# A change to a kernel

A Trainium2 kernel in Tile. Each change is traced through the code before it is run; then its result is given, and at the end why.

## The inputs

From the reference program:

~~~python
D_MODEL = 1024
BATCH = 1
SEQ = 512
DEPTH = 2
N_MIXERS = 2
EXPAND = 2
D_INNER = EXPAND * D_MODEL
M_HEADS = 4
M_HEAD_DIM = D_INNER // M_HEADS
CONV_WIDTH = 4
G_HEADS = 4
G_KEY_DIM = D_INNER // 2
G_KEY_HEAD = G_KEY_DIM // G_HEADS
G_VAL_HEAD = D_INNER // G_HEADS
G_GATE_RANK = 16
G_GATE_TAU = 16.0
G_IN_WIDTH = 2 * G_KEY_DIM + 2 * D_INNER + G_GATE_RANK
CHUNK = 64
NORM_EPS = 1e-6
N_MLSTM_LAYERS = (DEPTH + 1) // 2
N_GLA_LAYERS = DEPTH // 2
kernel_name = 'hybrid_mlstm_gla_sandwich'
_drawn_inputs = setup_inputs
def setup_inputs(seed: int = 0) -> dict:
    key = jax.random.key(seed)
    ks = jax.random.split(key, 24)
    nA, nB, E, D = N_MLSTM_LAYERS, N_GLA_LAYERS, D_INNER, D_MODEL
    def nrm(k, shape, scale=1.0):
        return jax.random.normal(k, shape, jnp.float32) * scale
    f_bias = jnp.linspace(3.0, 6.0, M_HEADS, dtype=jnp.float32)[None, :] + nrm(ks[10], (nA, M_HEADS), 0.1)
    i_bias = nrm(ks[11], (nA, M_HEADS), 0.1)
    return {
        'x': nrm(ks[0], (BATCH, SEQ, D)),
        'pre_norm_w': 1.0 + nrm(ks[1], (DEPTH, D), 0.02),
        'post_norm_w': 1.0 + nrm(ks[2], (DEPTH, D), 0.02),
        'm_w_in': nrm(ks[3], (nA, D, 2 * E), D ** -0.5),
        'm_conv_w': nrm(ks[4], (nA, CONV_WIDTH, E), CONV_WIDTH ** -0.5),
        'm_conv_b': nrm(ks[5], (nA, E), 0.02),
        'm_wq': nrm(ks[6], (nA, M_HEADS, M_HEAD_DIM, M_HEAD_DIM), M_HEAD_DIM ** -0.5),
        'm_wk': nrm(ks[7], (nA, M_HEADS, M_HEAD_DIM, M_HEAD_DIM), M_HEAD_DIM ** -0.5),
        'm_wv': nrm(ks[8], (nA, M_HEADS, M_HEAD_DIM, M_HEAD_DIM), M_HEAD_DIM ** -0.5),
        'm_w_gate': nrm(ks[9], (nA, 3 * E, 2 * M_HEADS), 0.1 * (3 * E) ** -0.5),
        'm_b_gate': jnp.concatenate([i_bias, f_bias], axis=-1),
        'm_norm_w': 1.0 + nrm(ks[12], (nA, E), 0.02),
        'm_skip': 1.0 + nrm(ks[13], (nA, E), 0.02),
        'm_w_out': nrm(ks[14], (nA, E, D), E ** -0.5),
        'g_w_in': nrm(ks[15], (nB, D, G_IN_WIDTH), D ** -0.5),
        'g_w_gate_up': nrm(ks[16], (nB, G_GATE_RANK, G_KEY_DIM), G_GATE_RANK ** -0.5),
        'g_b_gate': nrm(ks[17], (nB, G_KEY_DIM), 0.1),
        'g_norm_w': 1.0 + nrm(ks[18], (nB, E), 0.02),
        'g_w_out': nrm(ks[19], (nB, E, D), E ** -0.5),
    }
def setup_inputs(seed=0):
    import zlib
    import numpy as np
    out = dict(_drawn_inputs(seed))
    spreads = {}
    factors = {}
    for name, (base, spread) in spreads.items():
        noise = np.random.default_rng([zlib.crc32(name.encode()), seed]).standard_normal(out[name].shape)
        drawn = base * np.exp(spread * noise) if base else spread * noise
        out[name] = __import__('jax').numpy.asarray(drawn.astype(out[name].dtype))
    for name, factor in factors.items():
        out[name] = (out[name] * factor).astype(out[name].dtype)
    return out
~~~

## The kernel

This version passes the check below.

~~~python
from contextlib import ExitStack
import numpy as np
import concourse.bass as bass
import concourse.tile as tile
from concourse import mybir
from concourse._compat import with_exitstack
F32 = mybir.dt.float32
F32R = mybir.dt.float32r
I32 = mybir.dt.int32
AF = mybir.ActivationFunctionType
ALU = mybir.AluOpType
AX = mybir.AxisListType
P = 128
T = 512
D = 1024
E = 2048
KD = D // P
KE = E // P
NH = 4
HT = 4
EPS = 1e-6
NEG = -1.0e30
OFF = [0, 512, 896, 1152]
WID = [512, 384, 256, 128]
SW = 1280
PV_PRE = 0
PV_POST = 16
PV_CW = 32
PV_CB = 96
PV_MNW = 112
PV_SKIP = 128
PV_GB = 144
PV_GNW = 152
PV_BI = 168
PV_BF = 169
NPV = 170
MAX_HALF = 32.0
NT2 = 63
LA = 2
def exact_scores(nc, A, G, qraw, kraw, sq, masks, tmps, pss, mm, lvl_masks):
    for i in range(2):
        nc.sync.dma_start(masks[i], lvl_masks[i])
    e, sc = tmps
    for h in range(NH):
        nc.vector.memset(A[h], 0.0)
        for lv, half in enumerate([256, 128, 64, 32, 16, 8, 4, 2, 1, 0]):
            for i in range(2):
                g, q, k = (z[2 * h + i] for z in (G, qraw, kraw))
                if half == 0:
                    nc.vector.tensor_copy(sq[i], q)
                    nc.vector.tensor_copy(sq[2 + i], k)
                    continue
                gb = g.rearrange("p (b t) -> p b t", t=2 * half)
                nc.vector.tensor_sub(e.rearrange("p (b t) -> p b t", t=2 * half), gb,
                                     gb[:, :, half - 1:half].broadcast_to(list(gb.shape)))
                nc.scalar.activation(e, e, AF.Abs)
                nc.scalar.activation(e, e, AF.Exp, scale=-1.0 / 16)
                nc.vector.tensor_mul(sq[i], q, e)
                nc.vector.tensor_mul(sq[2 + i], k, e)
            if half >= P:
                for sb in range(4):
                    s0 = sb * P
                    if s0 % (2 * half) >= half:
                        continue
                    t0 = s0 - s0 % (2 * half) + half
                    ps = pss[sb % 2]
                    for i in range(2):
                        mm(ps[:, 0:half], sq[2 + i][:, s0:s0 + P], sq[i][:, t0:t0 + half], i == 0, i == 1)
                    a0 = OFF[sb] + t0 - s0
                    nc.scalar.mul(A[h][:, a0:a0 + half], ps[:, 0:half], 1.0 / 16)
                continue
            m = masks[(lv - 2) // 4][:, (lv - 2) % 4 * P:((lv - 2) % 4 + 1) * P]
            for sb in range(4):
                ps = pss[sb % 2]
                sl = slice(sb * P, (sb + 1) * P)
                for i in range(2):
                    mm(ps[:, 0:P], sq[2 + i][:, sl], sq[i][:, sl], i == 0, i == 1)
                nc.scalar.mul(sc[:, sl], ps[:, 0:P], 1.0 / 16)
                nc.vector.copy_predicated(A[h][:, OFF[sb]:OFF[sb] + P], m, sc[:, sl])
@with_exitstack
def tile_mlstm_gla(ctx, tc, xT, pvec, cst, wg, wgv, w_min, w_qk, w_v, w_mout,
                   w_gqk, w_gr, w_gu, w_gv, w_gz, w_gout, lvl_masks, outT):
    nc = tc.nc
    cp = ctx.enter_context(tc.tile_pool(name="cp", bufs=1))
    wp = ctx.enter_context(tc.tile_pool(name="wp", bufs=3))
    tp = ctx.enter_context(tc.tile_pool(name="tp", bufs=1))
    dp = ctx.enter_context(tc.tile_pool(name="dp", bufs=1, space=bass.MemoryType.DRAM))
    pp = ctx.enter_context(tc.tile_pool(name="pp", bufs=1, space=bass.MemoryType.PSUM))
    ctx.enter_context(tc.manual_schedule(engines={mybir.EngineType.PE, mybir.EngineType.Activation,
                                                  mybir.EngineType.DVE}))
    def t2(name, dt=F32):
        return tp.tile([P, T], dt, tag="t2", bufs=NT2, name=name)
    def t2s(name, n, dt=F32):
        return [t2(f"{name}{i}", dt) for i in range(n)]
    def t5(name, dt=F32):
        return tp.tile([P, SW], dt, tag="t5", bufs=7, name=name)
    def psum(name):
        return pp.tile([P, T], F32, tag="ps", bufs=8, name=name)
    def mm(out, lhsT, rhs, start, stop):
        nc.tensor.matmul(out, lhsT=lhsT, rhs=rhs, start=start, stop=stop)
    HALF = [slice(0, T // 2), slice(T // 2, T)]
    FULL = slice(0, T)
    table = [None]
    def use(name):
        if table[0] != name:
            nc.scalar.preload_act_table_set(name)
            table[0] = name
    LNEXP, SILU = "natural_log_exp_and_others", "silu_and_others"
    def split(hi, lo, src):
        nc.scalar.copy(hi, src)
        nc.vector.tensor_sub(lo, src, hi.bitcast(F32))
    jobs, laters, steps, spare = [], [], [], []
    def job(fn, *srcs, n=1, b=0, la=LA):
        jobs.append((fn, srcs, n, b, la))
    def later(k, fn):
        laters.append([k, fn])
    def load_raw(src):
        raw = wp.tile([P, 1024], F32, tag="raw", name="raw")
        nc.sync.dma_start(raw, src)
        return raw
    def split_chunk(raw, kind):
        if kind == "ring":
            hi = wp.tile([P, 1024], F32R, tag="whi", name="whi")
            lo = wp.tile([P, 1024], F32R, tag="wlo", name="wlo")
        elif kind == "keep":
            hi, lo = t5("khi", F32R)[:, 0:1024], t5("klo", F32R)[:, 0:1024]
        else:
            hi, lo = t2s("khi", 2, F32R), t2s("klo", 2, F32R)
            for i in range(2):
                split(hi[i], lo[i], raw[:, i * T:(i + 1) * T])
            return hi, lo
        split(hi, lo, raw)
        return [hi[:, 0:T], hi[:, T:]], [lo[:, 0:T], lo[:, T:]]
    def part(w, off, n):
        return w[off // T][:, off % T:off % T + n]
    def run_jobs():
        srcs = [x for j in jobs for x in j[1]]
        raws, ready, used = [], [], 0
        for fn, ss, n, b, la in jobs:
            used += len(ss)
            while len(ready) < min(used + la, len(srcs)):
                while len(raws) < min(len(ready) + 3, len(srcs)):
                    raws.append(load_raw(srcs[len(raws)][0]))
                i = len(ready)
                ready.append(split_chunk(raws[i], srcs[i][1]))
            due = [x for x in laters if x[0] <= 1]
            for x in laters:
                x[0] -= 1
            for x in due:
                laters.remove(x)
                x[1]()
            for _ in range(n):
                if steps:
                    steps.pop(0)()
            for _ in range(b):
                if spare:
                    spare.pop(0)()
            fn(*ready[used - len(ss):used])
        assert not steps and not laters and not spare
        jobs.clear()
    ring = lambda ap: (ap, "ring")
    keep = lambda ap: (ap, "keep")
    use(SILU)
    xt = t2s("x", KD)
    pv = cp.tile([P, NPV], F32, name="pv")
    nc.scalar.dma_start(pv, pvec)
    def col(i, rows=P):
        return pv[0:rows, i:i + 1]
    raw0 = [wp.tile([P, 1024], F32, tag="raw", name="raw") for _ in range(2)]
    cs = cp.tile([P, 4 * P + 20], F32, name="cs")
    def load_half(i, j):
        sl = slice(j * T, (j + 1) * T)
        nc.sync.dma_start(raw0[i][:, sl], w_min[i][:, sl])
    for k in range(KD):
        nc.sync.dma_start(xt[k], xT[k * P:(k + 1) * P])
        if k < 2:
            load_half(k, 0)
        elif k == 3:
            load_half(0, 1)
            load_half(1, 1)
    nc.sync.dma_start(cs, cst)
    ident = cs[:, 0:P]
    ones_f = cs[:, P:2 * P]
    selg = cs[:, 3 * P:4 * P]
    csr = cp.tile([P, 3 * P + 20], F32R, name="csr")
    ident_r = csr[:, 0:P]
    ones_r = csr[:, P:2 * P]
    mneg_r = csr[:, 2 * P:3 * P]
    sel_r = csr[:, 3 * P:3 * P + 20]
    epst = cp.tile([P, 1], F32, name="epst")
    nc.vector.memset(epst, EPS)
    tiny = cp.tile([P, 1], F32, name="tiny")
    nc.vector.memset(tiny, 1e-37)
    warm = t2("warm", F32R)
    nc.vector.memset(warm.bitcast(F32), 0.0)
    wps = psum("warm")
    for _ in range(9):
        mm(wps, warm[:, 0:P], warm, True, True)
    def rstd_of(acc, n, sl=FULL):
        ps = psum("ssq")[:, sl]
        mm(ps, ones_f, acc[:, sl], True, True)
        rs = t2("rs")
        use(LNEXP)
        nc.scalar.activation(rs[:, sl], ps, AF.Ln, bias=epst, scale=1.0 / n)
        nc.scalar.activation(rs[:, sl], rs[:, sl], AF.Exp, scale=-0.5)
        return rs
    def add_square(acc, src, sl=FULL, eng=nc.vector):
        sq = t2("sq")
        nc.scalar.square(sq[:, sl], src)
        if acc is None:
            return sq
        eng.tensor_add(acc[:, sl], acc[:, sl], sq[:, sl])
        return acc
    def proj(ps, chunk, rhi, rlo, start=True, stop=True, sl=FULL):
        whi, wlo = chunk
        n = len(rhi)
        for k in range(n):
            wh, wl = part(whi, k * P, P), part(wlo, k * P, P)
            mm(ps, wh, rhi[k][:, sl], start and k == 0, False)
            mm(ps, wh, rlo[k][:, sl], False, False)
            mm(ps, wl, rhi[k][:, sl], False, stop and k == n - 1)
    def natural(pss, chunk, base, lhi, llo, total):
        whi, wlo = chunk
        for kk in range(2):
            k = base + kk
            wh, wl = whi[kk], wlo[kk]
            for st in range(4):
                tb = slice(st * P, (st + 1) * P)
                mm(pss[st], lhi[k][:, tb], wh, k == 0, False)
                mm(pss[st], lhi[k][:, tb], wl, False, False)
                mm(pss[st], llo[k][:, tb], wh, False, k == total - 1)
    ghi, glo = t2s("ghi", KD, F32R), t2s("glo", KD, F32R)
    first = []
    fps = [psum(f"u0{i}") for i in range(2)]
    def first_mm(i, k):
        (whi, wlo), ps = first[i], fps[i]
        wh, wl = part(whi, k * P, P), part(wlo, k * P, P)
        mm(ps, wh, ghi[k], k == 0, False)
        mm(ps, wh, glo[k], False, False)
        mm(ps, wl, ghi[k], False, k == KD - 1)
    def split_half(raw, hl, i):
        sl = slice(i * T, (i + 1) * T)
        split(hl[0][:, sl], hl[1][:, sl], raw[:, sl])
    wfirst = [[wp.tile([P, 1024], F32R, tag=t, name=t) for t in ("whi", "wlo")] for _ in range(2)]
    first = [[[w[:, 0:T], w[:, T:]] for w in hl] for hl in wfirst]
    for k in range(KD):
        nc.scalar.activation(ghi[k], xt[k], AF.Identity, scale=col(PV_PRE + k))
        nc.vector.scalar_tensor_tensor(glo[k], xt[k], col(PV_PRE + k), ghi[k].bitcast(F32),
                                       op0=ALU.mult, op1=ALU.subtract)
        if k < 2:
            split_half(raw0[k], wfirst[k], 0)
        elif k == 3:
            for i in range(2):
                split_half(raw0[i], wfirst[i], 1)
        first_mm(0, k)
        if k:
            for kk in ((0, 1) if k == 1 else (k,)):
                first_mm(1, kk)
    nc.vector.tensor_copy(csr[:, 0:3 * P], cs[:, 0:3 * P])
    nc.vector.tensor_copy(csr[:, 3 * P:], cs[:, 4 * P:])
    wgs = t2("wgs")[:, 0:256].rearrange("p (a b) -> p a b", b=8)
    wgr = t2("wgr", F32R).rearrange("p (a b) -> p a b", b=16)
    nc.scalar.dma_start(wgs, wg)
    hhi, hlo = t2s("hhi", KD, F32R), t2s("hlo", KD, F32R)
    uc_d = dp.tile([KE, P, T], F32, name="uc_d")
    gacc = psum("gacc")
    gcount = [0]
    def gate_add(w, hi, lo):
        for r in (hi, lo):
            mm(gacc[0:16, :], w, r, gcount[0] == 0, False)
            gcount[0] += 1
    vg = cp.tile([P, NH, 4, 8], F32, name="vg")
    vmean = cp.tile([P, 4 * NH], F32, name="vmean")
    def v_gate_load(h, g):
        st["wv", h, g] = t2("wv")
        nc.sync.dma_start(st["wv", h, g], wgv[h, g:g + 1, :].broadcast_to([P, T]))
    def v_gate(h, g, i):
        j, w, o = t2("vp"), st["wv", h, g], vg[:, h, i, g:g + 1]
        if (g + i) % 2 and (h < NH - 1 or g < 4):
            nc.gpsimd.tensor_mul(j, V[h][i], w)
            later(2, lambda: nc.scalar.activation(j, j, AF.Copy, accum_out=o))
        else:
            nc.vector.scalar_tensor_tensor(j, V[h][i], 1.0, w, op0=ALU.mult, op1=ALU.mult, accum_out=o)
        if i == 3 and g + 4 < 8:
            v_gate_load(h, g + 4)
    def v_gates(h):
        for g in range(4):
            v_gate_load(h, g)
        spare.extend([lambda g=g, i=i: v_gate(h, g, i) for g in range(8) for i in range(4)])
    def v_gates_end():
        for h in range(1, NH):
            nc.vector.tensor_add(vg[:, 0], vg[:, 0], vg[:, h])
        for i in range(4):
            mm(gacc[0:8, i * P:(i + 1) * P], vg[:, 0, i, :], ident, False, i == 3)
    A = [None] * NH
    V = [None] * NH
    st = {}
    uh, ul, ch, cl, q, kq = ({} for _ in range(6))
    def u_split(n, src):
        uh[n], ul[n] = t2("uhi", F32R), t2("ulo", F32R)
        split(uh[n], ul[n], src)
    def u_conv(n, src):
        c = t2("conv")
        nc.scalar.activation(c, src, AF.Identity, bias=col(PV_CB + n), scale=col(PV_CW + 48 + n))
        for j in range(1, 4):
            nc.vector.scalar_tensor_tensor(c[:, j:], src[:, 0:T - j], col(PV_CW + 16 * (3 - j) + n),
                                           c[:, j:], op0=ALU.mult, op1=ALU.add)
        def act():
            uc = t2("uc")
            use(SILU)
            nc.scalar.activation(uc, c, AF.Silu)
            ch[n], cl[n] = t2("chi", F32R), t2("clo", F32R)
            split(ch[n], cl[n], uc)
            us = t2("us")
            nc.scalar.mul(us, uc, col(PV_SKIP + n))
            nc.sync.dma_start(uc_d[n], us)
        later(1, act)
    def u_scaled(ns, pss):
        us = t2s("u32", len(ns))
        for u, ps in zip(us, pss):
            nc.vector.tensor_mul(u, ps, st["rsx"])
        for n, u in zip(ns, us):
            u_split(n, u)
        steps.extend([lambda n=n, u=u: u_conv(n, u) for n, u in zip(ns, us)])
    def h_step(ks):
        hs = t2s("hf", len(ks))
        for k, hf in zip(ks, hs):
            nc.vector.scalar_tensor_tensor(hf, xt[k], col(PV_PRE + k), st["rsx"], op0=ALU.mult, op1=ALU.mult)
        for k, hf in zip(ks, hs):
            split(hhi[k], hlo[k], hf)
    def u_job(n):
        def run(chunk):
            ps = psum("u")
            if n < 4:
                proj(ps, chunk, ghi, glo)
                fps.append(ps)
            else:
                proj(ps, chunk, hhi, hlo)
                u_split(n, ps)
                u_conv(n, ps)
            if n == 2:
                acc = None
                for k in range(KD):
                    acc = add_square(acc, xt[k])
                st["accx"] = acc
            if n == 3:
                st["rsx"] = rstd_of(st["accx"], D)
                u_scaled(range(4), fps)
                steps.extend([lambda k=k: h_step((k, k + 1)) for k in range(0, KD, 2)])
        job(run, ring(w_min[n]), b=3)
    def v_evac(h, pss):
        V[h] = t2s(f"V{h}", 4)
        for i in range(4):
            nc.scalar.activation(V[h][i], pss[i], AF.Copy, accum_out=vmean[:, 4 * h + i:4 * h + i + 1])
        c = vmean[:, 4 * h:4 * h + 4]
        nc.vector.tensor_scalar_mul(c, c, -1.0 / T)
        v_gates(h)
    def v_job(h, c):
        def run(chunk):
            if c == 0:
                st["v"] = [psum("v") for _ in range(4)]
            pss = st["v"]
            natural(pss, chunk, 2 * c, [uh[4 * h + i] for i in range(4)], [ul[4 * h + i] for i in range(4)], 4)
            if c == 1:
                later(2 if h else 1, lambda: v_evac(h, pss))
        job(run, ring(w_v[2 * h + c]), n=1, b=4)
    def qk_job(h, which, c):
        d = (q, kq)[which]
        def run(chunk):
            whi, wlo = chunk
            for e in range(2):
                n = 4 * h + 2 * c + e
                ps = psum("qk")
                for k in range(4):
                    wh, wl = part(whi, k * 256 + e * P, P), part(wlo, k * 256 + e * P, P)
                    mm(ps, wh, ch[4 * h + k], k == 0, False)
                    mm(ps, wh, cl[4 * h + k], False, False)
                    mm(ps, wl, ch[4 * h + k], False, k == 3)
                d[n] = t2("qkh", F32R), t2("qkl", F32R)
                split(*d[n], ps)
            def gates():
                for e in range(2):
                    n = 4 * h + 2 * c + e
                    gate_add(wgr[:, 16 * which + n, :], *d[n])
            later(2 if h else 3, gates)
        job(run, ring(w_qk[which, 2 * h + c]), n=1, b=(1, 4, 4, 6)[h])
    def score(h):
        A[h] = t5(f"A{h}")
        for sb in range(4):
            ps = psum("sc")
            ts = slice(sb * P, T)
            sl = slice(sb * P, (sb + 1) * P)
            o = ps[:, 0:WID[sb]]
            for i in range(4):
                n = 4 * h + i
                mm(o, kq[n][0][:, sl], q[n][0][:, ts], i == 0, False)
                mm(o, kq[n][0][:, sl], q[n][1][:, ts], False, False)
                mm(o, kq[n][1][:, sl], q[n][0][:, ts], False, i == 3)
            nc.scalar.mul(A[h][:, OFF[sb]:OFF[sb] + WID[sb]], o, float(T) ** -0.5)
    zs = [None] * KE
    znext = [0]
    raw_z = []
    def z_job(n=1, b=0, early=False):
        i = znext[0]
        znext[0] += 1
        def run(chunk):
            ps = psum("z")
            proj(ps, chunk, *((ghi, glo) if early else (hhi, hlo)))
            def evac():
                zs[i] = t2(f"z{i}")
                if early:
                    nc.vector.tensor_mul(zs[i], ps, st["rsx"])
                else:
                    nc.scalar.copy(zs[i], ps)
                raw_z.append(i)
            later(1, evac)
        job(run, ring(w_min[16 + i]), n=n, b=b)
    def silu_z():
        use(SILU)
        for i in raw_z:
            nc.scalar.activation(zs[i], zs[i], AF.Silu)
        raw_z.clear()
    nc.scalar.copy(wgr[:, :, 0:8], wgs)
    nc.vector.tensor_sub(wgr[:, :, 8:16], wgs, wgr[:, :, 0:8].bitcast(F32))
    for h in range(NH):
        for i in range(4):
            if 4 * h + i >= 2:
                u_job(4 * h + i)
        if h == 0:
            for _ in range(2):
                z_job(n=2, early=True)
        for c in range(2):
            v_job(h, c)
        if h:
            job(lambda h=h: score(h - 1), b=8)
        for which in range(2):
            for c in range(2):
                qk_job(h, which, c)
    R16 = 16
    br = tp.tile([P, T], F32R, tag="br", name="br")
    ac = cp.tile([P, 4 * R16], F32, name="ac")
    g = {}
    def rows(name):
        g[name] = t2(name)[0:R16, :]
        return g[name]
    def gates1():
        v_gates_end()
        nc.vector.memset(br.bitcast(F32), 0.0)
        nc.vector.memset(rows("zr"), 0.0)
        nc.scalar.copy(rows("gs"), gacc[0:16, :])
    def gates2():
        ips, fps = psum("ips"), psum("fps")
        mm(fps[0:R16, :], selg[0:16, 16:32], g["gs"], True, True)
        mm(ips[0:R16, :], selg[0:16, 0:16], g["gs"], True, True)
        gi, ab, lf = rows("gi"), rows("ab"), rows("lf")
        nc.scalar.activation(ab, fps[0:R16, :], AF.Abs, bias=col(PV_BF, R16))
        nc.vector.tensor_scalar(lf, fps[0:R16, :], scalar1=col(PV_BF, R16), scalar2=0.0,
                                op0=ALU.add, op1=ALU.min)
        use(LNEXP)
        nc.scalar.activation(ab, ab, AF.Exp, scale=-1.0)
        nc.scalar.activation(ab, ab, AF.Ln, bias=1.0)
        nc.scalar.activation(gi, ips[0:R16, :], AF.Identity, bias=col(PV_BI, R16))
        nc.vector.tensor_sub(lf, lf, ab)
        mrow, fm, gl, ar, bb = (rows(n) for n in ("mrow", "fm", "gl", "ar", "bb"))
        nc.vector.tensor_tensor(fm.rearrange("p (b t) -> p b t", t=P), lf.rearrange("p (b t) -> p b t", t=P),
                                selg[0:R16, 32:36].unsqueeze(2).broadcast_to([R16, 4, P]), op=ALU.mult)
        nc.vector.tensor_tensor_scan(gl, fm, g["zr"], 0.0, op0=ALU.add, op1=ALU.add)
        nc.vector.tensor_sub(ar, gi, gl)
        nc.vector.tensor_tensor_scan(mrow, lf, gi, 0.0, op0=ALU.add, op1=ALU.max)
        nc.vector.tensor_scalar_max(mrow, mrow, 0.0)
        nc.vector.tensor_sub(bb, gl, mrow)
    def gates3():
        nc.scalar.copy(br[0:16, :], g["bb"])
        nc.scalar.copy(br[64:80, :], g["mrow"])
        nc.vector.tensor_sub(br[32:48, :], g["bb"], br[0:16, :].bitcast(F32))
        nc.vector.tensor_sub(br[96:112, :], g["mrow"], br[64:80, :].bitcast(F32))
        aps = psum("aps")
        for sb in range(4):
            nc.tensor.transpose(aps[:, sb * R16:(sb + 1) * R16], g["ar"][:, sb * P:(sb + 1) * P],
                                ident[0:R16, 0:R16])
        nc.vector.tensor_copy(ac, aps[:, 0:4 * R16])
    yhi, ylo = [None] * KE, [None] * KE
    S, VS, EM = {}, {}, {}
    def split_scores(h):
        S[h] = t5("shi", F32R), t5("slo", F32R)
        split(*S[h], A[h])
    W = {}
    def decay(h):
        use(LNEXP)
        W[h] = t5("w")
        for sb in range(4):
            ps = psum("dm")
            j = 4 * h + sb
            n = WID[sb]
            mm(ps[:, 0:n], sel_r[0:112, j:j + 1].broadcast_to([112, P]), br[0:112, sb * P:T], True, False)
            mm(ps[:, 0:P], ident_r, mneg_r, False, True)
            nc.scalar.activation(W[h][:, OFF[sb]:OFF[sb] + n], ps[:, 0:n], AF.Exp,
                                 bias=ac[:, sb * R16 + j:sb * R16 + j + 1])
        mps = psum("mps")
        mm(mps, sel_r[0:112, 16 + h:17 + h].broadcast_to([112, P]), br[0:112, :], True, True)
        EM[h] = t2("em")
        nc.scalar.activation(EM[h], mps, AF.Exp, scale=-1.0)
    def weigh(h):
        nc.vector.tensor_mul(A[h], A[h], W[h])
    def split_v(h):
        VS[h] = t2s("vhi", 4, F32R), t2s("vlo", 4, F32R)
        for i in range(4):
            hi, lo = VS[h][0][i], VS[h][1][i]
            vm = vmean[:, 4 * h + i:4 * h + i + 1]
            nc.scalar.activation(hi, V[h][i], AF.Identity, bias=vm)
            nc.vector.scalar_tensor_tensor(lo, V[h][i], vm, hi.bitcast(F32), op0=ALU.add, op1=ALU.subtract)
    def attend(ps, h, vt):
        vs = slice(vt * P, (vt + 1) * P)
        (shi, slo), (vhi, vlo) = S[h], VS[h]
        for sb in range(4):
            o = ps[:, sb * P:T]
            sl = slice(OFF[sb], OFF[sb] + WID[sb])
            mm(o, vhi[sb][:, vs], shi[:, sl], sb == 0, False)
            mm(o, vhi[sb][:, vs], slo[:, sl], False, False)
            mm(o, vlo[sb][:, vs], shi[:, sl], False, sb == 3)
    HC, ACC, E2, NUM = {}, {}, {}, {}
    def m_num(h):
        den = psum("den")
        shi, slo = S[h]
        for sb in range(4):
            sl = slice(OFF[sb], OFF[sb] + WID[sb])
            mm(den[:, sb * P:T], ones_r, shi[:, sl], sb == 0, False)
            mm(den[:, sb * P:T], ones_r, slo[:, sl], False, sb == 3)
        ad = t2("ad")
        nc.scalar.activation(ad, den, AF.Abs)
        nc.vector.tensor_max(ad, ad, EM[h])
        if steps:
            steps.pop(0)()
        NUM[h] = [psum("num") for _ in range(4)]
        sqs = []
        for vt in range(4):
            attend(NUM[h][vt], h, vt)
            sqs.append(t2("sq"))
            nc.scalar.square(sqs[vt], NUM[h][vt])
            if vt:
                nc.gpsimd.tensor_add(sqs[0], sqs[0], sqs[vt])
        ACC[h] = sqs[0]
        E2[h] = t2("e2")
        nc.scalar.activation(E2[h], ad, AF.Square, scale=EPS ** 0.5)
    def m_scale(h):
        HC[h] = t2s("hc", 4)
        for vt in range(4):
            n = 4 * h + vt
            nc.vector.scalar_tensor_tensor(HC[h][vt], NUM[h][vt], col(PV_MNW + n), zs[n], op0=ALU.mult, op1=ALU.mult)
    def load_uc(n):
        st["uc", n] = t2("ucr")
        nc.sync.dma_start(st["uc", n], uc_d[n])
    def m_skip(h):
        for vt in range(4):
            n = 4 * h + vt
            if vt < 2:
                load_uc(n + 2)
            nc.gpsimd.tensor_mul(zs[n], st["uc", n], zs[n])
    def m_rstd(h):
        ps = psum("ssq")
        mm(ps, ones_f, ACC[h], True, True)
        rs = t2("rs")
        use(LNEXP)
        nc.vector.scalar_tensor_tensor(rs, ps, 1.0 / T, E2[h], op0=ALU.mult, op1=ALU.add)
        nc.scalar.activation(rs, rs, AF.Ln, bias=tiny)
        nc.scalar.activation(rs, rs, AF.Exp, scale=-0.5)
        st["rs", h] = rs
    def g_rstd(h):
        st["rs", h] = rstd_of(ACC[h], T)
    def m_y(h, vts):
        for vt in vts:
            nc.vector.tensor_mul(HC[h][vt], HC[h][vt], st["rs", h])
        for vt in vts:
            nc.vector.tensor_add(HC[h][vt], HC[h][vt], zs[4 * h + vt])
    def y_split(h, vts):
        for vt in vts:
            n = 4 * h + vt
            yhi[n], ylo[n] = t2(f"yhi{n}", F32R), t2(f"ylo{n}", F32R)
            split(yhi[n], ylo[n], HC[h][vt])
    z_job(b=8)
    job(lambda: score(NH - 1))
    job(gates1)
    job(silu_z, n=0)
    z_job()
    job(silu_z, n=0)
    job(gates2)
    z_job()
    z_job()
    job(gates3)
    z_job()
    job(lambda: (decay(0), weigh(0), split_scores(0), split_v(0)))
    job(lambda: (load_uc(0), load_uc(1)), n=0)
    z_job()
    job(lambda: (decay(1), steps.extend([lambda: None, lambda: (weigh(1), split_scores(1))])))
    def head_steps(h):
        m_rstd(h)
        if h + 2 < NH:
            decay(h + 2)
        m_y(h, (0, 1))
        if h + 1 == NH:
            m_y(h, (2, 3))
            y_split(h, range(4))
        else:
            steps.extend([lambda: (split_v(h + 1), m_y(h, (2, 3)), silu_z(), load_uc(4 * h + 4), load_uc(4 * h + 5)),
                          lambda: None,
                          lambda: y_split(h, range(4))])
            if h + 2 < NH:
                steps.append(lambda: (weigh(h + 2), split_scores(h + 2)))
    OUT = {}
    NF = 3
    def out_full(layer, n, mid=None):
        def run(chunk):
            for half in range(2):
                OUT["ps", n, half] = psum("op")[:, HALF[half]]
                proj(OUT["ps", n, half], chunk, yhi[0:8], ylo[0:8], True, False, HALF[half])
                if mid and half == 0:
                    mid()
        job(run, ring((w_mout, w_gout)[layer][2 * n]))
    def out_job(layer, n, c, half, after=None):
        sl = HALF[half]
        def run(chunk):
            r = slice(8 * c, 8 * c + 8)
            if c == 0:
                OUT["ps", n, half] = psum("op")[:, sl]
            ps = OUT["ps", n, half]
            assert c == 0 or all(yhi[r])
            proj(ps, chunk, yhi[r], ylo[r], c == 0, c == 1, sl)
            if c == 1:
                if n == 0 and half == 0:
                    OUT["o"] = t2s("o", KD)
                OUT["acc", half] = add_square(OUT["acc", half] if n else None, ps, sl)
                nc.scalar.mul(OUT["o"][n][:, sl], ps, col(PV_POST + KD * layer + n))
            if after:
                after()
        job(run, ring((w_mout, w_gout)[layer][2 * n + c]))
    def residual(layer, half, src, done):
        sl = HALF[half]
        xr = {}
        def load(k):
            if k < KD:
                xr[k] = t2("xr")[:, sl]
                nc.sync.dma_start(xr[k], src(k)[:, sl])
        def rstd():
            OUT["rs", half] = rstd_of(OUT["acc", half], D, sl)
            load(0)
            load(1)
        def add(k):
            o = OUT["o"]
            if k < KD:
                nc.vector.tensor_mul(o[k][:, sl], o[k][:, sl], OUT["rs", half][:, sl])
            if k > 1:
                done(k - 2, o[k - 2][:, sl], sl)
            if 1 <= k <= KD:
                nc.vector.tensor_add(o[k - 1][:, sl], o[k - 1][:, sl], xr[k - 1])
                load(k + 1)
        return rstd, add
    def out_stage(layer, early, after_half, done=0, ahead=0):
        for n in range(done, NF):
            out_full(layer, n, early if n == done and not layer else None)
            if n == done and layer:
                job(early, n=0)
        for n in range(NF, NF + ahead):
            out_job(layer, n, 0, 0)
        for half in range(2):
            for n in range(KD):
                if n >= NF + ahead * (half == 0):
                    out_job(layer, n, 0, half)
                out_job(layer, n, 1, half, after_half if (n, half) == (0, 1) else None)
    for h in range(NH):
        job(lambda h=h: (m_num(h), m_scale(h), m_skip(h)), n=0)
        if h < NH - 1:
            z_job()
            job(lambda h=h: head_steps(h), n=0)
            for i in range((2, 3, 0)[h]):
                z_job(n=i < 2)
            if h == 2:
                for n in range(2):
                    out_full(0, n)
    x1_d = dp.tile([KD, P, T], F32, name="x1_d")
    ghi2, glo2 = [None] * KD, [None] * KD
    x_rows = lambda k: xT[k * P:(k + 1) * P]
    acc2 = {}
    def x1_done(k, x1, sl):
        if ghi2[k] is None:
            ghi2[k], glo2[k] = t2(f"g2h{k}", F32R), t2(f"g2l{k}", F32R)
        nc.scalar.activation(ghi2[k][:, sl], x1, AF.Identity, scale=col(PV_PRE + 8 + k))
        nc.vector.scalar_tensor_tensor(glo2[k][:, sl], x1, col(PV_PRE + 8 + k),
                                       ghi2[k][:, sl].bitcast(F32), op0=ALU.mult, op1=ALU.subtract)
        acc2[sl.start] = add_square(acc2.get(sl.start), x1, sl, nc.gpsimd)
        nc.sync.dma_start(x1_d[k][:, sl], x1)
    def after_half0():
        rstd, add = residual(0, 0, x_rows, x1_done)
        steps.append(rstd)
        steps.extend([lambda k=k: add(k) for k in range(KD + 2)])
    rstdB, addB = residual(0, 1, x_rows, x1_done)
    out_stage(0, lambda: (head_steps(NH - 1), steps.extend([lambda: None] * 4 + [lambda i=i: gla_weights(i // 2, i % 2) for i in range(4)])),
              after_half0, 2, 2)
    wrst, guw = [None] * 2, [None] * 2
    def gla_weights(i, part):
        if i + part == 0:
            wgrr = st["wgrr"] = t2("wgrr")[:, 0:128].rearrange("p (a b) -> p a b", b=16)
            nc.sync.dma_start(wgrr, w_gr)
            st["wg5"] = t5("wrst", F32R), t5("guw", F32R)
        wr, gw = st["wg5"]
        if part:
            gur = st["gur"]
            guw[i] = gw[:, T * i:T * (i + 1)]
            nc.scalar.copy(guw[i][0:96], gur[0:96])
            nc.vector.tensor_sub(guw[i][64:96], gur[64:96], guw[i][64:96].bitcast(F32))
            return
        wrst[i] = wr[:, 384 * i:384 * (i + 1)].rearrange("p (k a b c) -> p k a b c", k=4, a=3, b=2)
        gur = st["gur"] = t2("gur")
        for g6 in range(6):
            nc.sync.dma_start(gur[16 * g6:16 * (g6 + 1), :], w_gu[:, i * T:(i + 1) * T])
        for g3 in range(3):
            ws, wd = st["wgrr"][:, 4 * i:4 * i + 4, :], wrst[i]
            nc.scalar.copy(wd[:, :, g3, 0, :], ws)
            nc.vector.tensor_sub(wd[:, :, g3, 1, :], ws, wd[:, :, g3, 0, :].bitcast(F32))
    rst = tp.tile([96, T], F32R, tag="br", name="rst")
    rs1 = cp.tile([P, T], F32, name="rs1")
    rcol = cp.tile([P, 4], F32, name="rcol")
    def low_rank(half):
        sl = HALF[half]
        ps = psum("rps")[0:96, sl]
        for k in range(KD):
            lw = wrst[k // 4][:, k % 4].rearrange("p a b c -> p (a b c)")
            mm(ps, lw, ghi2[k][:, sl], k == 0, False)
            mm(ps, lw, glo2[k][:, sl], False, k == KD - 1)
        st["rps", half] = ps
    def low_rank_evac(half):
        sl = HALF[half]
        r = t2("r")[0:96, sl]
        nc.vector.tensor_mul(r, st["rps", half], rs1[0:96, sl])
        nc.scalar.copy(rst[:, sl], r)
        nc.vector.tensor_sub(rst[32:64, sl], r[32:64], rst[32:64, sl].bitcast(F32))
    def pre_rstd(half):
        sl = HALF[half]
        ps = psum("ssq")[:, sl]
        mm(ps, ones_f, acc2[sl.start][:, sl], True, True)
        use(LNEXP)
        nc.scalar.activation(rs1[:, sl], ps, AF.Ln, bias=epst, scale=1.0 / D)
        nc.scalar.activation(rs1[:, sl], rs1[:, sl], AF.Exp, scale=-0.5)
    def rstd_columns():
        ps = psum("rc")
        for i in range(4):
            nc.tensor.transpose(ps[:, i * P:(i + 1) * P], rs1[:, i * P:(i + 1) * P], ident)
        nc.vector.tensor_copy(rcol, ps.rearrange("p (a b) -> p a b", b=P)[:, :, 0])
    G = [None] * 8
    nref = cp.tile([P, 8], F32, name="nref")
    psc, nsc, pbi, nbi = (cp.tile([P, 8], F32, name=f"gx{i}") for i in range(4))
    def gate_up(j):
        ps = psum("gu")
        mm(ps, guw[j // 4][0:96, j % 4 * P:(j % 4 + 1) * P], rst, True, True)
        ax, mn = t2("ax"), t2("mn")
        nc.scalar.activation(ax, ps, AF.Abs, bias=col(PV_GB + j))
        nc.vector.tensor_scalar(mn, ps, scalar1=col(PV_GB + j), scalar2=0.0, op0=ALU.add, op1=ALU.min)
        use(LNEXP)
        nc.scalar.activation(ax, ax, AF.Exp, scale=-1.0)
        nc.scalar.activation(ax, ax, AF.Ln, bias=1.0)
        G[j] = t2(f"G{j}")
        gg = G[j]
        nc.vector.tensor_tensor_scan(gg, mn, ax, 0.0, op0=ALU.add, op1=ALU.subtract)
        c = slice(j, j + 1)
        nc.vector.tensor_scalar_mul(nref[:, c], gg[:, T - 1:T], -1.0 / 32.0)
        nc.vector.tensor_scalar(psc[:, c], nref[:, c], scalar1=MAX_HALF, scalar2=1.0 / 16.0,
                                op0=ALU.is_le, op1=ALU.mult)
        nc.vector.tensor_scalar_mul(nsc[:, c], psc[:, c], -1.0)
        nc.vector.tensor_scalar(pbi[:, c], psc[:, c], scalar1=nref[:, c], scalar2=16.0,
                                op0=ALU.mult, op1=ALU.mult)
        nc.vector.tensor_scalar_mul(nbi[:, c], pbi[:, c], -1.0)
    qraw, kraw = [None] * 8, [None] * 8
    sqk = [None] * 2
    def gqk(which, j, chunk, sl=FULL):
        raw = (qraw, kraw)[which]
        if raw[j] is None:
            raw[j] = t2("qkraw")
        ps = psum("gqk")[:, sl]
        proj(ps, chunk, ghi2, glo2, True, True, sl)
        return lambda: nc.vector.tensor_mul(raw[j][:, sl], ps, rs1[:, sl])
    def gscale(which, j):
        e = t2("e")
        use(LNEXP)
        if which == 0:
            nc.scalar.activation(e, G[j], AF.Exp, scale=psc[:, j:j + 1], bias=pbi[:, j:j + 1])
        else:
            nc.scalar.activation(e, G[j], AF.Exp, scale=nsc[:, j:j + 1], bias=nbi[:, j:j + 1])
        if j < 4 and sqk[j // 2] is None:
            sqk[j // 2] = t2s(f"sqk{j // 2}", 4)
        nc.vector.tensor_mul(sqk[j // 2 % 2][2 * which + j % 2], (qraw, kraw)[which][j], e)
    def gscore(h):
        sq = sqk[h % 2]
        A[h] = t5(f"GA{h}")
        for sb in range(4):
            ps = psum("gsc")
            o = ps[:, 0:WID[sb]]
            for i in range(2):
                mm(o, sq[2 + i][:, sb * P:(sb + 1) * P], sq[i][:, sb * P:T], i == 0, i == 1)
            nc.scalar.mul(A[h][:, OFF[sb]:OFF[sb] + WID[sb]], o, 1.0 / 16)
            d = A[h][:, OFF[sb]:OFF[sb] + P]
            nc.gpsimd.affine_select(d, d, pattern=[[1, P]], compare_op=ALU.is_ge, fill=0.0, base=0,
                                    channel_multiplier=-1)
    kept = {}
    def kept_a(w, j, kind, la=LA):
        def run(chunk):
            kept[w, j] = chunk
            later(1, gqk(w, j, chunk, HALF[0]))
        job(run, (w_gqk[w, j], kind), n=2, la=la)
    def kept_b(w, j):
        job(lambda: later(2, gqk(w, j, kept[w, j], HALF[1])))
    head = [(0, 0), (1, 0), (0, 1), (1, 1), (0, 2)]
    job(lambda: pre_rstd(0), n=0)
    kept_a(*head[0], "keep")
    job(lambda: (rstdB(), steps.extend([lambda k=k: addB(k) for k in range(KD + 2)])), n=0)
    kept_a(*head[1], "keep")
    kept_a(*head[2], "keep2")
    job(lambda: low_rank(0), n=2)
    kept_a(*head[3], "keep2", 1)
    kept_a(*head[4], "keep2", 0)
    job(lambda: low_rank_evac(0), n=8, la=0)
    job(lambda: low_rank(1), la=0)
    kept_b(*head[0])
    job(lambda: pre_rstd(1))
    job(lambda: low_rank_evac(1))
    kept_b(*head[1])
    kept_b(*head[2])
    job(lambda: gate_up(0))
    kept_b(*head[3])
    job(lambda: gate_up(1))
    kept_b(*head[4])
    job(rstd_columns)
    def full_qk(w, j, after):
        def run(chunk):
            ev = gqk(w, j, chunk)
            later(1, lambda: (ev(), after and after()))
        job(run, ring(w_gqk[w, j]))
    rest = [(w, j) for h in range(NH) for w, j in ((0, 2 * h), (1, 2 * h), (0, 2 * h + 1), (1, 2 * h + 1))
            if (w, j) not in head]
    todo = [lambda: gate_up(2), lambda: (gscale(0, 0), gscale(1, 0)), lambda: gate_up(3),
            lambda: (gscale(0, 1), gscale(1, 1))]
    for j in range(2, 8):
        if j + 2 < 8:
            todo.append(lambda j=j: gate_up(j + 2))
        if j % 2 == 0:
            todo.append(lambda j=j: gscore(j // 2 - 1))
        if j < 7:
            todo.append(lambda j=j: (gscale(0, j), gscale(1, j)))
    for i, (w, j) in enumerate(rest):
        a, b = len(todo) * i // len(rest), len(todo) * (i + 1) // len(rest)
        full_qk(w, j, lambda fs=todo[a:b]: [f() for f in fs])
    def gv_job(h, c):
        def run(chunk):
            if c == 0:
                st["gv", h] = [psum("gv") for _ in range(4)]
            pss = st["gv", h]
            natural(pss, chunk, 2 * c, ghi2, glo2, 8)
            if c == 3:
                def evac():
                    VS[h] = t2s("gvhi", 4, F32R), t2s("gvlo", 4, F32R)
                    for i in range(4):
                        hi, lo = VS[h][0][i], VS[h][1][i]
                        nc.scalar.activation(hi, pss[i], AF.Identity, scale=rcol[:, i:i + 1])
                        nc.vector.scalar_tensor_tensor(lo, pss[i], rcol[:, i:i + 1], hi.bitcast(F32),
                                                       op0=ALU.mult, op1=ALU.subtract)
                later(1, evac)
        job(run, ring(w_gv[h, c]))
    mx = cp.tile([P, 1], F32, name="mx")
    mx1 = cp.tile([1, 1], F32, name="mx1")
    wide = cp.tile([1, 1], I32, name="wide")
    def range_test():
        mxp = psum("mxp")
        nc.tensor.transpose(mxp[0:1, 0:P], mx, ident)
        nc.vector.reduce_max(mx1, mxp[0:1, 0:P], axis=AX.X)
        nc.vector.tensor_scalar(wide, mx1, scalar1=MAX_HALF, scalar2=None, op0=ALU.is_gt)
    def branch():
        pss = [psum("lv") for _ in range(2)]
        for ps in pss:
            nc.vector.memset(ps[:, 0:1], 0.0)
        flag = nc.values_load(wide[0:1, 0:1], min_val=0, max_val=1)
        with tc.If(flag):
            exact_scores(nc, A, G, qraw, kraw, sqk[0], [t.bitcast(I32) for t in sqk[1][0:2]], sqk[1][2:4],
                         pss, mm, lvl_masks)
        table[0] = None
    def g_att(h):
        pt = t2s("pt", 4)
        acc = None
        for vt in range(4):
            n = 4 * h + vt
            ps = psum("o")
            attend(ps, h, vt)
            nc.vector.scalar_tensor_tensor(pt[vt], ps, col(PV_GNW + n), zs[n], op0=ALU.mult, op1=ALU.mult)
            acc = add_square(acc, ps)
        HC[h], ACC[h] = pt, acc
    def g_y(h, vt):
        n = 4 * h + vt
        y = HC[h][vt]
        nc.vector.tensor_mul(y, y, st["rs", h])
        if vt:
            y_split(h, [vt - 1])
        if vt == 3:
            y_split(h, [3])
    def gz_job(n):
        def run(chunk):
            ps = psum("gz")
            proj(ps, chunk, ghi2, glo2)
            zs[n] = t2(f"gz{n}")
            nc.vector.tensor_mul(zs[n], ps, rs1)
            def act():
                use(SILU)
                nc.scalar.activation(zs[n], zs[n], AF.Silu)
            later(1, act)
        job(run, ring(w_gz[n]))
    job(lambda: nc.vector.reduce_max(mx, nref, axis=AX.X), n=0)
    gz_job(0)
    job(lambda: (range_test(), gscale(0, 7), gscale(1, 7)))
    gz_job(1)
    job(lambda: gscore(NH - 1))
    gz_job(2)
    job(branch)
    gz_job(3)
    for c in range(4):
        gv_job(0, c)
    job(lambda: split_scores(0))
    for h in range(NH):
        if h + 1 < NH:
            for c in range(4):
                gv_job(h + 1, c)
        job(lambda h=h: g_att(h))
        if h + 1 < NH:
            gz_job(4 * h + 4)
            job(lambda h=h: (g_rstd(h), split_scores(h + 1)), n=0)
            for i in range(1, 4):
                gz_job(4 * h + 4 + i)
                job(lambda h=h, i=i: (g_y(h, i - 1), g_y(h, 3) if i == 3 else None))
    def early1():
        g_rstd(NH - 1)
        steps.extend([lambda v=v: (g_y(NH - 1, v), g_y(NH - 1, v + 1)) for v in (0, 2)])
    def x_done(k, x, sl):
        nc.sync.dma_start(outT[k * P:(k + 1) * P, sl], x)
    x1_rows = lambda k: x1_d[k]
    def after_half1():
        rstd, add = residual(1, 0, x1_rows, x_done)
        steps.append(rstd)
        steps.extend([lambda k=k: add(k) for k in range(KD + 2)])
    out_stage(1, early1, after_half1)
    last_rstd, last_add = residual(1, 1, x1_rows, x_done)
    job(lambda: (last_rstd(), [last_add(k) for k in range(KD + 2)]), n=11)
    run_jobs()
def _host(inputs):
    a = {k: np.ascontiguousarray(np.asarray(v)) for k, v in inputs.items()}
    cc = np.ascontiguousarray
    out = {}
    out["xT"] = cc(a["x"].reshape(T, D).T)
    pm = lambda v: v.reshape(-1, P).T
    c1 = lambda v: np.concatenate([np.repeat(v, 4), np.zeros(P - 16, np.float32)])[:, None]
    bg = a["m_b_gate"].reshape(8)
    out["pvec"] = cc(np.concatenate([
        pm(a["pre_norm_w"]), pm(a["post_norm_w"]), pm(a["m_conv_w"]), pm(a["m_conv_b"]),
        pm(a["m_norm_w"]), pm(a["m_skip"]), pm(a["g_b_gate"]), pm(a["g_norm_w"]),
        c1(bg[:4]), c1(bg[4:])], axis=1))
    cst = np.zeros((P, 4 * P + 20), np.float32)
    cst[:, 0:P] = np.eye(P)
    cst[:, P:2 * P] = 1.0
    s, t = np.meshgrid(np.arange(P), np.arange(P), indexing="ij")
    cst[:, 2 * P:3 * P] = np.where(t < s, NEG, 0.0)
    for h in range(4):
        for sb in range(4):
            j = 4 * h + sb
            for base in (0, 8):
                cst[base + h, 3 * P + j] = 1.0
                cst[base + 4 + h, 3 * P + 16 + j] = 1.0
            cst[j, 3 * P + 32:3 * P + 36] = (np.arange(4) >= sb)
            cst[j, 4 * P + j] = 1.0
            cst[32 + j, 4 * P + j] = 1.0
        cst[64 + 4 * h, 4 * P + 16 + h] = 1.0
        cst[96 + 4 * h, 4 * P + 16 + h] = 1.0
    out["cst"] = cst
    mg = a["m_w_gate"].reshape(48, P, 8)
    out["wg"] = cc(mg[:32].transpose(1, 0, 2))
    out["wgv"] = cc(a["m_w_gate"].reshape(3, 4, 512, 8)[2].transpose(0, 2, 1))
    wv = a["m_wv"].reshape(4, 512, 512)
    colc = lambda w, kt, n: cc(w.reshape(kt, P, w.shape[1] // n, n).transpose(2, 1, 0, 3).reshape(-1, P, kt * n))
    rowc = lambda w: cc(w.reshape(w.shape[0] // 256, 2, P, w.shape[1]).transpose(0, 2, 1, 3).reshape(-1, P, 1024))
    out["w_min"] = colc(a["m_w_in"].reshape(D, 2 * E), 8, P)
    out["w_qk"] = np.stack([np.concatenate([colc(a[n].reshape(4, 512, 512)[h], 4, 256) for h in range(4)])
                            for n in ("m_wq", "m_wk")])
    out["w_v"] = np.concatenate([rowc(wv[h]) for h in range(4)])
    outc = lambda w: cc(w.reshape(2, 8, P, 8, P).transpose(3, 0, 2, 1, 4).reshape(16, P, 1024))
    out["w_mout"] = outc(a["m_w_out"].reshape(E, D))
    gw = a["g_w_in"].reshape(D, 6160)
    out["w_gqk"] = np.stack([colc(gw[:, 0:1024], 8, P), colc(gw[:, 1024:2048], 8, P)])
    out["w_gr"] = cc(gw[:, 6144:].reshape(8, P, 16).transpose(1, 0, 2))
    out["w_gu"] = cc(a["g_w_gate_up"].reshape(16, 1024))
    out["w_gv"] = np.stack([rowc(cc(gw[:, 2048 + 512 * h:2048 + 512 * (h + 1)])) for h in range(4)])
    out["w_gz"] = colc(gw[:, 4096:6144], 8, P)
    out["w_gout"] = outc(a["g_w_out"].reshape(E, D))
    lm = np.zeros((8, P, P), np.int32)
    for i, half in enumerate([64, 32, 16, 8, 4, 2, 1]):
        lm[i] = (s // (2 * half) == t // (2 * half)) & (s % (2 * half) < half) & (t % (2 * half) >= half)
    lm[7] = s == t
    out["lvl_masks"] = lm.reshape(2, 4, P, P).transpose(0, 2, 1, 3).reshape(2, P, 4 * P)
    return {k: cc(v) for k, v in out.items()}
_INS = ["xT", "pvec", "cst", "wg", "wgv", "w_min", "w_qk", "w_v", "w_mout",
        "w_gqk", "w_gr", "w_gu", "w_gv", "w_gz", "w_gout", "lvl_masks"]
def kernel(**inputs):
    import concourse.bacc as bacc
    from concourse.bass_utils import run_bass_kernel_spmd
    host = _host(inputs)
    nc = bacc.Bacc("TRN2", target_bir_lowering=False, num_devices=1)
    arrays, args = {}, []
    for name in _INS:
        arr = host[name]
        arrays[f"in_{name}"] = arr
        args.append(nc.dram_tensor(f"in_{name}", arr.shape, mybir.dt.from_np(arr.dtype), kind="ExternalInput").ap())
    args.append(nc.dram_tensor("out_dram", (D, T), F32, kind="ExternalOutput").ap())
    with tile.TileContext(nc) as tc:
        tile_mlstm_gla(tc, *args)
    r = run_bass_kernel_spmd(nc, [arrays], core_ids=[0])
    return np.ascontiguousarray(r.results[0]["out_dram"].T).reshape(1, T, D)
~~~

## The check

Each version is built for the chip and then run in the instruction-level simulator with its race detector on. The run must end, and the outputs must be finite and agree with the reference within bounds. A version can fail by a data race, a semaphore race, a deadlock, NaN or inf, wrong values, a read of memory that it has not written, or a refusal by the build. The simulator fills memory that was never written with NaN and refuses most reads of bytes that still belong to an earlier tile. Tile gives a tile its slot at its first write; tiles of one tag take their slots in the order in which the code first writes them, while other ready work may be reordered; a deadlock over slots is found when the kernel is built.

## Change 1, to the kernel above

~~~diff
--- before.py
+++ after.py
@@ -35,8 +35,8 @@
 PV_BF = 169
 NPV = 170
 MAX_HALF = 32.0
-NT2 = 63
-LA = 2
+NT2 = 59
+LA = 3
 def exact_scores(nc, A, G, qraw, kraw, sq, masks, tmps, pss, mm, lvl_masks):
     for i in range(2):
         nc.sync.dma_start(masks[i], lvl_masks[i])
@@ -120,8 +120,8 @@
         return raw
     def split_chunk(raw, kind):
         if kind == "ring":
-            hi = wp.tile([P, 1024], F32R, tag="whi", name="whi")
-            lo = wp.tile([P, 1024], F32R, tag="wlo", name="wlo")
+            hi = wp.tile([P, 1024], F32R, tag="whi", bufs=4, name="whi")
+            lo = wp.tile([P, 1024], F32R, tag="wlo", bufs=4, name="wlo")
         elif kind == "keep":
             hi, lo = t5("khi", F32R)[:, 0:1024], t5("klo", F32R)[:, 0:1024]
         else:
@@ -241,7 +241,7 @@
     def split_half(raw, hl, i):
         sl = slice(i * T, (i + 1) * T)
         split(hl[0][:, sl], hl[1][:, sl], raw[:, sl])
-    wfirst = [[wp.tile([P, 1024], F32R, tag=t, name=t) for t in ("whi", "wlo")] for _ in range(2)]
+    wfirst = [[wp.tile([P, 1024], F32R, tag=t, bufs=4, name=t) for t in ("whi", "wlo")] for _ in range(2)]
     first = [[[w[:, 0:T], w[:, T:]] for w in hl] for hl in wfirst]
     for k in range(KD):
         nc.scalar.activation(ghi[k], xt[k], AF.Identity, scale=col(PV_PRE + k))
@@ -343,6 +343,8 @@
                 for k in range(KD):
                     acc = add_square(acc, xt[k])
                 st["accx"] = acc
+                nc.scalar.copy(wgr[:, :, 0:8], wgs)
+                nc.vector.tensor_sub(wgr[:, :, 8:16], wgs, wgr[:, :, 0:8].bitcast(F32))
             if n == 3:
                 st["rsx"] = rstd_of(st["accx"], D)
                 u_scaled(range(4), fps)
@@ -420,8 +422,6 @@
         for i in raw_z:
             nc.scalar.activation(zs[i], zs[i], AF.Silu)
         raw_z.clear()
-    nc.scalar.copy(wgr[:, :, 0:8], wgs)
-    nc.vector.tensor_sub(wgr[:, :, 8:16], wgs, wgr[:, :, 0:8].bitcast(F32))
     for h in range(NH):
         for i in range(4):
             if 4 * h + i >= 2:
~~~

### Trace

1. The diff, in order.
 - `NT2 = 63` becomes 59: slots of SBUF tag `t2` (2 KiB per partition each).
 - `LA = 2` becomes 3: how many chunks `run_jobs` splits ahead.
 - `split_chunk`, kind "ring": tags `whi` and `wlo` get `bufs=4` in place of the pool's 3 (4 KiB each).
 - `wfirst`: the same `bufs=4` on its two pairs.
 - `u_job`, `n == 2`: the two instructions that fill `wgr` from `wgs` are added.
 - The same two instructions leave the place before the loop over heads.

2. Space. `t2` loses 4 × 2048 = 8192 bytes per partition. `whi` and `wlo` each gain 4096, together 8192. The total stays as it was, so space is no cause of a refusal.

3. Ring depth. Does a lookahead of 3 overrun four slots? A job that uses chunk c has `used = c + 1`, so the loop splits up to chunk c + 3 before `fn`. The first job uses chunk 0, and chunks 0 to 3 are wanted; `wfirst` holds two slots, whose matmuls precede all jobs. In a middle trip chunk c + 3 takes the slot of chunk c - 1, whose matmuls were written in an earlier job. At the end `min(..., len(srcs))` stops it. `raws` holds at most `len(ready) + 3` entries, three of them unsplit, as its three slots permit. This closes.

4. The moved `wgr` fill. Who reads it first? `gate_add(wgr[:, 16 * which + n, :], ...)` runs in `gates`, `later(3)` from the head-0 qk jobs, long after the first job (`u_job(2)`). `wgs` has been loaded by `nc.scalar.dma_start(wgs, wg)`. The operands are the same SBUF tiles as before. Written before read.

5. Kept chunks. Let s be the index of `head[0]`. With lookahead 3, the "keep2" chunk s + 2 is split at job s - 1, the last out job (n=7, c=1). Its four `t2` tiles come after n=7 c=0, the last reader of `yhi[0:8]` and `ylo[0:8]`, so 16 slots are free by then. Job s - 2 is the tight one: `yhi`/`ylo` 32, `o` 8, `ghi2`/`glo2` 16, `OUT["acc", 1]` 1, `acc2` 1 and one `sq` make 59. The `xr` tiles and the half-0 `rs` are spent by `add(9)`. It fits 59 exactly.

6. `t2` in the mLSTM front, at head 3. Does 59 hold there? Held on entering `u_job(12)` and still at u15: `hhi`/`hlo` 16 (later z jobs read them), `wgr` 1, `zs[0:2]` 2, `V[0..2]` 12 (for `split_v`), and q and k of head 2, hi and lo, 16, read last by `score(2)`. Sum 47. The u jobs add `uh`/`ul` 8 and `ch`/`cl` 8, plus temporaries. That is over 63 in plain program order, which disagrees with the passing constant. The resolution is that PE keeps its own order and may run ahead: `v_job(3, 0)` and `(3, 1)` need only `uh`, `ul` and chunks already split, so PE can free all eight `uh`/`ul` tiles while ScalarE waits for a slot.

7. Which tiles remain at the worst point, `act` of u15, run as a due item at the start of job v(3,0)? The spare pops must be counted first. `v_evac(2)` is due at the first qk job of head 2; the four qk jobs pop 4 each (16), and u12 to u15 pop 3 each (28). u15 pops indices 25, 26 and 27: (g,i) = (6,1), (6,2), (6,3). By `(g + i) % 2`, (6,1) and (6,3) take the GpSimd path, whose `vp` tile is read by a `later(2, ...)` ScalarE activation. Added during u15, those become due at v(3,1), one job after `act`. So two `vp` tiles are held. The one from u14, (5,2), is due at v(3,0) and stands before `act` in the list, so it is freed. `wv` for g=7 was loaded at index 15 and its reads are indices 28 to 31, popped after `act`: one more tile.

8. Counting through `act` with PE as far ahead as possible:
 - `uc` for n=15: 47 + 6 (`ch`/`cl` of 12 to 14) + 1 `conv` + 1 `uc` + 2 `vp` + 1 `wv` = 58.
 - `Silu` frees `conv`; `ch[15]` and `cl[15]` give 47 + 8 + 1 + 2 + 1 = 59.
 - `us = t2("us")`, written by `nc.scalar.mul(us, uc, ...)`, reads `uc`, so `uc` is still held: 60.
 With 63 slots this passes; with 59 it lacks one.

9. Can any of the 59 be freed without ScalarE passing that `us`?
 - Head-2 q and k: every `sb` of `score(2)` reads all 16 tiles. PSUM has 8 `ps` slots: `gacc` takes 1 and the four `v` tiles of head 3 take 4, leaving 3. `sb` 0 to 2 can be filled, but `sb` 3 needs a bank that the score's own `nc.scalar.mul` evacuates, later in ScalarE's order. Not free.
 - `ch`/`cl` of head 3, `hhi`/`hlo` and `wgr`: their remaining readers are matmuls behind `score(2)` on PE.
 - `V` and `zs`: their remaining readers include ScalarE or DVE work well after this point.
 - The two `vp`: their readers are ScalarE activations behind `us`.
 - `wv` of g=7: each of its four readers first writes a new `vp`, and first writes within a tag keep code order, so these follow `us`.
 - `uc`: its last reader is the `us` instruction itself.
 No slot returns; the wait is a cycle.

10. Does the larger lookahead relieve it? It only splits weight chunks earlier, in the `whi`/`wlo` tags, and PE was already assumed past v(3,1). The moved `wgr` leaves `wgr` live in both versions. Neither changes the 60.

11. The ring depth, the space, the kept chunks and the `wgr` move hold. The one fault is the `t2` pool: 60 tiles needed at the u15 `us` write against 59 slots, with every holder behind ScalarE's own blocked instruction. It depends on fixed engine orders and so should be met on every schedule; the margin is a single slot. The build is expected to find a deadlock over slots.

Verdict before the run: it deadlocks (chance of passing: 13 in 100).

### Result

The version deadlocked.

~~~text
DeadlockException: Deadlock detected!
Tile us_2270 (needed by I-2271, InstActivation from kernel.py::315) is waiting for a slot of tag 't2' of pool 'tp' (bufs=59); all of that tag's slots are held by V00_596, V01_597, V02_598, V03_599, V10_1206, V11_1207, V12_1208, V13_1209, V20_1808, V21_1809, V22_1810, V23_1811, chi_2097, chi_2153, chi_2210, chi_2266, clo_2098, clo_2154, clo_2211, clo_2267, hhi0_214, hhi1_215, hhi2_216, hhi3_217, hhi4_218, hhi5_219, hhi6_220, hhi7_221, hlo0_222, hlo1_223, hlo2_224, hlo3_225, hlo4_226, hlo5_227, hlo6_228, hlo7_229, qkh_1848, qkh_1865, qkh_1898, qkh_1915, qkh_1954, qkh_1971, qkh_2010, qkh_2027, qk [cut]
Tile raw_2400 (needed by I-2401, InstDMACopy from kernel.py::119) is waiting for a slot of tag 'raw' (without tag= or offset=, a tile's tag is its name) of pool 'wp' (bufs=3); all of that tag's slots are held by raw_2200, raw_2257, raw_2309.
Tile sc_2386 (needed by I-2387, InstMatmult from kernel.py::100) is waiting for a slot of tag 'ps' of pool 'pp' (bufs=8); all of that tag's slots are held by gacc_231, sc_2344, sc_2358, sc_2372, v_2281, v_2282, v_2283, v_2284.
If the tiles on a line above must be live at the same time, raise bufs= for their tag or give some of them another tag.
  line 1015, in kernel: with tile.TileContext(nc) as tc:
~~~

## Trying a fix

Steps 7 to 9 found this fault. The message's us_2270, waiting on tag t2 with bufs=59, is step 8's sixtieth tile; chi_2266 and clo_2267 are likely its ch[15] and cl[15]. The holder list is cut after qkh_2027, so wv and vp there are likely only.

~~~diff
--- before.py
+++ after.py
@@ -279,5 +279,5 @@
         if (g + i) % 2 and (h < NH - 1 or g < 4):
             nc.gpsimd.tensor_mul(j, V[h][i], w)
-            later(2, lambda: nc.scalar.activation(j, j, AF.Copy, accum_out=o))
+            later(1, lambda: nc.scalar.activation(j, j, AF.Copy, accum_out=o))
         else:
             nc.vector.scalar_tensor_tensor(j, V[h][i], 1.0, w, op0=ALU.mult, op1=ALU.mult, accum_out=o)
~~~

With later(1) both vp readers precede u15's act in laters, so the us write needs 58 slots. A hidden second peak, the writes of qk_job(3, 0, 1), held six vp tiles for 61; now three, for 58. ScalarE waits on GpSimd a job sooner, without a cycle. Space is unchanged. The main risk is the out stage, which step 5 counts at exactly 59. Chance of passing: 80 in 100.

The patched version passed the check.

The run confirms that the one-line patch removes the deadlock, and that step 5's exact fit of 59 builds; it does not test the 61 counted for `qk_job(3, 0, 1)` alone, and nothing was run on a chip. The patch cures the fault: two `vp` tiles come back before `us` is written. It gives up one job of slack between GpSimd's multiply and ScalarE's sum.

## Why change 1 failed

The deciding rule is that a tile keeps its slot until its last accessor, so a deferred reader prolongs the hold; it comes from Tile's slot rules. ScalarE cannot reach that reader while an earlier instruction of its own waits for a slot. The printed part of the message's holder list ends before any `vp`; that two `vp` tiles are among the holders is counted in step 7 and borne out by the patch, which moves only the deferred readers. Before the change `NT2 = 63` protected these lines, three above the 60 needed.

On a chip. The build stops while the instructions are being ordered, so no program exists and nothing reaches a chip.

The trace in hindsight. Steps 7 to 9 decided it: the pop count, the sum against 59, and the check that no holder drains. Recounted, 16 + 12 = 28 pops, and 47 + 8 + 1 + 2 + 1 = 59 before `us`; both stand.

The result confirms that PE ran ahead past head 3's V matmuls: four `v` banks are held and a fourth `sc` waits, as step 9 said.

Step 11's margin of a single slot holds for the `us` write, but its "one fault" misses a second peak. By the forecast's count a later point wanted 61; no run tested that count alone.

The failing build gets past the moved `wgr` fill, written in `u_job(2)`, and the early part of the ring; it does not reach the tight 59 of step 5. The patched version keeps all three and passes, so those doubts close as well.

To carry over. When a change lowers `bufs` for a shared tag, count the tiles live at the peak, in each engine's own order, including short-lived ones whose deferred reader stands behind the waiting instruction. Then check whether the release of any holder depends on another pool that is itself full, here the eight PSUM banks.
